# A change to a kernel

A Trainium2 kernel in raw Bass. Each change is traced through the code before it is run; then its result is given, and at the end why.

## The inputs

From the reference program:

~~~python
D_MODEL = 1024
BATCH = 1
SEQ = 256
DEPTH = 2
GRID_W = 64
CTX_LEN = 256
EPS = 1e-6
ROPE_THETA = 10000.0
NEG = -1e30
HEAD_DIM = 64
BLOCK = 128
WINDOW = 128
FOURIER_DIM = D_MODEL // 2
FOURIER_GROUPS = 4
FOURIER_GROUP_DIM = FOURIER_DIM // FOURIER_GROUPS
WIN_HEADS = (D_MODEL // 2) // HEAD_DIM
WIN_KV_HEADS = WIN_HEADS // 4
MIX_IN_DIM = FOURIER_DIM + (WIN_HEADS + 2 * WIN_KV_HEADS) * HEAD_DIM
DIFF_HEADS = D_MODEL // (2 * HEAD_DIM)
FFN_DIM = 2816
N_EXPERTS = 8
TOP_K = 2
EXPERT_DIM = 7 * D_MODEL // 2
kernel_name = "hybrid_fourier_window_diffattn_moe_dit"
_drawn_inputs = setup_inputs
def setup_inputs(seed: int = 0) -> dict:
    key = jax.random.key(seed)
    ks = jax.random.split(key, 20)
    n_even = (DEPTH + 1) // 2
    n_odd = DEPTH // 2
    f32 = jnp.float32
    def w(k, shape, fan_in, gain=1.0):
        return jax.random.normal(k, shape, f32) * (gain * fan_in ** -0.5)
    return {
        "x": jax.random.normal(ks[0], (BATCH, SEQ, D_MODEL), f32),
        "c": jax.random.normal(ks[1], (BATCH, D_MODEL), f32),
        "ctx": jax.random.normal(ks[2], (BATCH, CTX_LEN, D_MODEL), f32),
        "c_ctx": jax.random.normal(ks[3], (D_MODEL,), f32),
        "ada_w": w(ks[4], (DEPTH, D_MODEL, 6 * D_MODEL), D_MODEL, 0.5),
        "ada_b": 0.01 * jax.random.normal(ks[5], (DEPTH, 6 * D_MODEL), f32),
        "norm_g": 1.0 + 0.01 * jax.random.normal(ks[6], (DEPTH, 4, D_MODEL), f32),
        "mix_in_w": w(ks[7], (n_even, D_MODEL, MIX_IN_DIM), D_MODEL),
        "mix_out_w": w(ks[8], (n_even, D_MODEL, D_MODEL), D_MODEL),
        "win_sink": 0.5 * jax.random.normal(ks[9], (n_even, WIN_HEADS), f32),
        "diff_qkv_w": w(ks[10], (n_odd, D_MODEL, 3 * D_MODEL), D_MODEL),
        "diff_out_w": w(ks[11], (n_odd, D_MODEL, D_MODEL), D_MODEL),
        "diff_lambda": 0.1 * jax.random.normal(ks[12], (n_odd, 4, HEAD_DIM), f32),
        "diff_subln_g": 1.0 + 0.01 * jax.random.normal(ks[13], (n_odd, 2 * HEAD_DIM), f32),
        "ffn_in_w": w(ks[14], (n_even, D_MODEL, 2 * FFN_DIM), D_MODEL),
        "ffn_out_w": w(ks[15], (n_even, FFN_DIM, D_MODEL), FFN_DIM),
        "router_w": w(ks[16], (n_odd, D_MODEL, N_EXPERTS), D_MODEL),
        "expert_in_w": w(ks[17], (n_odd, N_EXPERTS, D_MODEL, 2 * EXPERT_DIM), D_MODEL),
        "expert_out_w": w(ks[18], (n_odd, N_EXPERTS, EXPERT_DIM, D_MODEL), EXPERT_DIM),
    }
def setup_inputs(seed=0):
    import zlib
    import numpy as np
    out = dict(_drawn_inputs(seed))
    spreads = {}
    factors = {'norm_g': 3.357, 'win_sink': 64.0, 'diff_subln_g': 26.904}
    for name, (base, spread) in spreads.items():
        noise = np.random.default_rng([zlib.crc32(name.encode()), seed]).standard_normal(out[name].shape)
        drawn = base * np.exp(spread * noise) if base else spread * noise
        out[name] = __import__('jax').numpy.asarray(drawn.astype(out[name].dtype))
    for name, factor in factors.items():
        out[name] = (out[name] * factor).astype(out[name].dtype)
    return out
~~~

## The kernel

This version passes the check below. Parts that the changes do not touch are left out, as marked.

~~~python
from contextlib import ExitStack
import math
import numpy as np
import concourse.bass as bass
from concourse import mybir
F32 = mybir.dt.float32
F32R = mybir.dt.float32r
I32 = mybir.dt.int32
ACT = mybir.ActivationFunctionType
ALU = mybir.AluOpType
AX_X = mybir.AxisListType.X
P = 128
D = 1024
DK = D // P
SEQ = 256
TILES = 4
XT = 2
# ... lines 18 to 20 left out
FFN = 2816
FG = FFN // 256
NE = 8
ED = 3584
# ... lines 25 to 30 left out
ADA_CH = 12
B_ADA0 = 0
B_MIXIN = 8
# ... lines 34 to 36 left out
B_FFNOUT = B_FFNIN + 2 * FG
B_QKV = B_FFNOUT + FG
B_ATT1 = B_QKV + 12
B_DOUT = B_ATT1 + 16
B_MOE = B_DOUT + 4
IN_BLOCKS = 4 * EJ
# ... lines 43 to 49 stand in the diff
T_ALL = T_MOE + 128 * 3 + 16
def constant_tables():
    t = np.zeros((P, T_ALL), np.float64)
    r = np.arange(P)
# ... lines 54 to 57 left out
    for tile in range(XT):
        tok = tile * P + r
        for axis, pos in enumerate((tok // 64, tok % 64)):
            ang = (pos[:, None].astype(np.float32) * inv[None, :]).astype(np.float64)
            at = T_ROPE + tile * 32 + axis * 16
# ... lines 63 to 79 left out
def backbone(nc, x, c, ctx_in, c_ctx, ada_w, ada_b, norm_g, mix_in_w, mix_out_w, win_sink, diff_qkv_w,
# ... lines 81 to 85 left out
    RES = sb("residual", [P, TILES, D])
# ... lines 87 to 89 left out
    ID = sb("ident", [P, P])
    CST = sb("cond_stationary", [P, DK, P], F32R)
    MROW = sb("mod_rows", [40, 2, P])
    COL = sb("mod_cols", [P, 40])
# ... lines 94 to 99 left out
    RSTD = sb("rstd", [P, 16])
# ... lines 101 to 112 left out
    LG = sb("logits", [P, 10, XT, NE])
# ... lines 114 to 121 left out
    HT, WORK, MODB, T2 = area(("h_t", [P, 2, DK, 512], F32R), ("work", [P, 12288], F32),
# ... lines 123 to 133 left out
    def act_split(part, k):
        return ASP[:, part, k, :] if k < 2 else HT[:, part, (k - 2) % 8, :]
# ... lines 136 to 155 left out
    ACTF = work(0, FFN // P, 512)
# ... lines 157 to 163 left out
    XN = {0: work(5120, TILES, D), 1: work(0, TILES, D), 2: work(4096, TILES, D)}
# ... lines 165 to 180 left out
    mod = nc.dram_tensor("mod_scratch", [2, 2, 6 * D], F32, kind="Internal").ap()
    ps = stack.enter_context(nc.psum_tensor("ps", [P, 8, 512], F32))
    def sem(name):
        return stack.enter_context(nc.semaphore(name))
# ... lines 185 to 208 stand in the diff
        return [(w[k0 * P:(k0 + 2) * P, 0:D].rearrange("(k p) n -> p k n", p=P), (2, D), 0, P)]
    def ada_chunk(q):
        w = ada_w[q // ADA_CH]
# ... lines 212 to 221 left out
    for n in range(2):
        blocks += cols512(mix_out_w[0], 0, 512 * n),
        src = mix_out_w[0, 512:1024, 512 * n:512 * n + 512].rearrange("(g j d) n -> g d j n", g=2, j=4)
# ... lines 225 to 261 left out
        if q < 4:
            return 2 * q + 2
        return (B_ATT0 + 2 * (q - 4) if q < 16 else B_ATT1 + 2 * (q - 16)) + 2
    def wait_stored(eng, n):
        eng.wait_ge(mod_stored[0], 16 * ((n - 3) // 2))
        eng.wait_ge(mod_stored[1], 16 * ((n - 4) // 2))
    UNIT_BANK = {0: ((1, 2, 3, 0), (4, 5, 6, 7)), 1: ((1, 2, 3, 0), (4, 5, 6, 7)), 2: ((1, 2, 3, 0), (2, 3, 6, 7))}
    block = stack.enter_context(nc.Block())
    @block.sync
    def _(sp):
        sp.dma_start(MROW[0:8, 0, :], c[0].rearrange("(k p) -> k p", p=P)).then_inc(crow_in, 16)
        sp.dma_start(MROW[8:16, 0, :], c_ctx.rearrange("(k p) -> k p", p=P)).then_inc(crow_in, 16)
        sp.dma_start(BI0, ada_b[0:1, 0:2048].broadcast_to([2, 2048])).then_inc(bias0_in, 16)
        sp.dma_start(ID[:], tables[:, T_ID:T_ID + P]).then_inc(crow_in, 16)
        for b, parts in enumerate(blocks):
            if b == 5:
                sp.dma_start(T2[:, 0:448], tables[:, T_TRI:T_TRI + 448]).then_inc(tab_in, 16)
                sp.dma_start(SINK[:], win_sink.broadcast_to([P, 8])).then_inc(tab_in, 16)
            if b == 8:
                sp.dma_start(DFT, tables[:, T_DFT:T_DFT + 1280]).then_inc(tab_in, 16)
                sp.dma_start(GSUB[:, 0:1], diff_subln_g.rearrange("a p -> p a")).then_inc(small_in, 16)
                sp.dma_start(RW[:], router_w[0].rearrange("(k p) e -> p k e", p=P)).then_inc(small_in, 16)
            if b >= RAW:
                sp.wait_ge(lo_done, b - RAW + 1)
            for src, dims, p0, pn in parts:
                sp.dma_start(slot_view(b % RAW, dims, p0, pn), src).then_inc(landed[b % RAW], 16)
            if b == 3:
                for t in range(TILES):
                    src = (x if t < XT else ctx_in)[0, (t % 2) * P:(t % 2 + 1) * P, :]
                    sp.dma_start(RES[:, t, :], src).then_inc(res_in, 16)
        def experts(rnd):
            with sp.Fori(0, NE) as e:
                for i in range(EB):
                    slot = (B_MOE + i) % RAW
                    sp.wait_ge(lo_done, moe_base(rnd) + e * EB + (i - RAW + 1))
                    if i < IN_BLOCKS:
                        j, k0 = i // 4, 2 * (i % 4)
                        for u in range(2):
                            src = expert_in_w[0, e, k0 * P:(k0 + 2) * P, ED * u + 512 * j:ED * u + 512 * j + 512]
                            sp.dma_start(slot_view(slot, (2, 2, 512, u), 0, P),
                                         src.rearrange("(k p) n -> p k n", p=P)).then_inc(landed[slot], 16)
                    else:
                        k0 = 2 * (i - IN_BLOCKS)
                        src = expert_out_w[0, e, k0 * P:(k0 + 2) * P, :].rearrange("(k p) n -> p k n", p=P)
# ... lines 306 to 312 left out
        for t in range(XT):
            sp.wait_ge(fin_rdy, t + 1)
            sp.dma_start(out[0, t * P:(t + 1) * P, :], RES[:, t, :]).then_inc(out_done, 16)
        sp.wait_ge(out_done, 16 * XT)
    @block.gpsimd
    def _(pool):
        def bias(q):
            if q > 4:
                pool.wait_ge(ada_row, q)
            src = ada_b[q // ADA_CH:q // ADA_CH + 1, 512 * (q % ADA_CH):512 * (q % ADA_CH) + 512]
            pool.dma_start(BI, src.broadcast_to([2, 512])).then_inc(bias_in, 16)
        links = [0]
        def row(q):
            hi, lo = ada_rows(q)
            pool.wait_ge(ada_shift, q + 1)
            pool.wait_ge(bias0_in, 16) if q < 4 else pool.wait_ge(bias_in, 16 * (q - 3))
            links[0] += 1
            pool.tensor_tensor(hi, hi, lo, ALU.add).then_inc(pool_chain, 1)
            pool.wait_ge(pool_chain, links[0])
            bias_row = BI0[:, 512 * q:512 * q + 512] if q < 4 else BI
            pool.tensor_tensor(hi, hi, bias_row, ALU.add).then_inc(ada_row, 1)
        def store(q):
            pool.wait_ge(ada_row, q + 1)
            dst = mod[q // ADA_CH, :, 512 * (q % ADA_CH):512 * (q % ADA_CH) + 512]
            pool.dma_start(dst, ada_rows(q)[0]).then_inc(mod_stored[q % 2], 16)
        def mod_rows(s):
# ... lines 339 to 345 stand in the diff
                pool.dma_start(MROW[16 * st:16 * st + 16, s % 2, :], src).then_inc(rows_in[s], 16)
        def gate_rows(p):
            layer, piece, gi = [(0, 2, 1), (0, 5, 3), (1, 2, 1), (1, 5, 3)][p]
            gb, ngb = POST[p][0], POST[p][1]
            for st in range(gb.shape[1]):
                src = mod[layer, st:st + 1, piece * D:(piece + 1) * D]
                pool.dma_start(gb[:, st, :], src.broadcast_to([P, D])).then_inc(gate_in, 16)
            pool.dma_start(ngb, norm_g[layer, gi:gi + 1, :].broadcast_to([P, D])).then_inc(gate_in, 16)
        bias(4)
        pool.dma_start(MROW[32:40, 0, :], norm_g[0, 0].rearrange("(k p) -> k p", p=P)).then_inc(rows_in[0], 16)
# ... lines 356 to 364 left out
        pool.wait_ge(pv_done, 8)
        gate_rows(0)
        pool.wait_ge(used, B_FFNOUT + 5)
        gate_rows(1)
        pool.wait_ge(used, B_QKV)
# ... lines 370 to 388 left out
    def _(act):
        at = [0]
# ... lines 391 to 407 left out
        def shift(q):
            act.wait_ge(used, ada_end(q))
            if 2 <= q < 6:
                act.wait_ge(row_tr, q - 1)
            elif q >= 6:
                act.wait_ge(mod_stored[q % 2], 16 * ((q - 4) // 2))
            hi, lo = ada_rows(q)
            act.activation(hi, ps[0:2, 7, :], ACT.Copy)
            act.activation(lo, ps[32:34, 7, :], ACT.Copy).then_inc(ada_shift, 1)
        def norm_hi(s, st):
            for u in range(4):
                n = 8 * s + 4 * st + u
                act.wait_ge(tf_ready, n + 1)
                act.activation(HT[:, 0, 2 * u:2 * u + 2, 256 * st:256 * st + 256],
                               TF[s][:, n % 2, :].rearrange("p (k t) -> p k t", k=2), ACT.Copy).then_inc(ht_hi, 1)
# ... lines 423 to 425 left out
        def xn(s, event_n, tiles):
            act.wait_ge(rstd_ready, event_n)
            for t in tiles:
                act.activation(XN[s][:, t, :], RES[:, t, :], ACT.Copy, scale=RSTD[:, 4 + t:5 + t]).then_inc(xn_ready, 1)
        def boundary(p, first):
            s = p + 1
            for st in range(2):
                tiles = (2 * st, 2 * st + 1)
                if st == 0:
                    hi_upto(first + 1)
                act.wait_ge(prod_done, p + 1) if st == 0 else act.wait_ge(used, first)
                square_products(p, tiles)
# ... lines 438 to 441 left out
                if st == 0:
                    hi_upto(first + 2)
                for t in tiles:
# ... lines 445 to 451 stand in the diff
            if k >= 10:
# ... lines 453 to 463 stand in the diff
        for q in range(4):
            hi_upto(2 * q + 1 + SPL)
            shift(q)
            hi_upto(2 * q + 2 + SPL)
            if q == 1:
                act.wait_ge(res_in, 64)
                for t in range(TILES):
                    square(RES[:, t, :], JUNK0, 4 + t)
                sqrt(4, 4)
            if q == 2:
                xn(0, 1, range(TILES))
        for st in range(2):
            norm_hi(0, st)
        hi_upto(B_MIXIN + 2 + SPL)
        act.wait_ge(used, B_MIXIN + 2)
        act.activation(F_N, ps[:, 0:4, :], ACT.Copy).then_inc(f_copied, 1)
        hi_upto(B_MIXIN + 4 + SPL)
        act.wait_ge(used, B_MIXIN + 4)
# ... lines 482 to 484 left out
        ins.then_inc(q_ctx, 1)
        hi_upto(B_MIXIN + 5 + SPL)
        act.wait_ge(used, B_MIXIN + 5)
# ... lines 488 to 502 left out
        for j in range(4):
            act.wait_ge(qk_tr, j + 2)
            act.activation(QT0[:, j, :], ps[:, (j + 1) % 4, :], ACT.Copy).then_inc(qk_evac, 1)
        def exps0(g):
            nk = 512 if g < 4 else 256
            act.wait_ge(negmax, g + 1)
            if g:
                act.wait_ge(p_tr, 4 * min(g, 4) + 2 * max(g - 4, 0))
# ... lines 511 to 513 left out
            act.activation(ES[:], TS[:], ACT.Exp).then_inc(exps, 1)
        exps0(0)
        qn = 4
        for g in range(8):
# ... lines 518 to 521 left out
            shift(qn)
            hi_upto(u + 2 + SPL)
            for c_ in range(nk // P):
                act.wait_ge(p_tr, base + c_ + 1)
                act.activation(PT0[:, c_, :], ps[:, 4 + c_ % 2, :],
# ... lines 527 to 536 stand in the diff
            kv, t = g % 2, g // 2
            act.activation(HT[HD * kv:HD * kv + HD, 0, 4:8, t * P:t * P + P],
                           ps[HD * kv:HD * kv + HD, 6, :].rearrange("p (j q) -> p j q", j=4),
                           ACT.Copy).then_inc(z_hi, 1)
        hi_upto(B_MIXOUT + 2 + SPL)
        boundary(0, B_FFNIN)
        for i in range(FG):
            if i == FG - 1:
# ... lines 545 to 547 left out
            if i < FG - 1:
                hi_upto(B_FFNIN + 2 * i + 2 + SPL)
            act.wait_ge(used, B_FFNIN + 2 * i + 2)
            if i:
# ... lines 552 to 560 stand in the diff
        def nat_evac_q(n):
            act.wait_ge(nat_tr, n + 1)
            b0 = 4 * (n % 2)
            if n < 2:
                act.activation(QT1[:, 4 * n:4 * n + 4, :],
                               ps[:, b0 + 2:b0 + 4, :].rearrange("p b (j t) -> p (b j) t", j=2),
                               ACT.Copy).then_inc(nat_evac, 1)
            else:
                act.activation(KT1[:, 4 * (n - 2):4 * (n - 2) + 4, :], ps[:, b0:b0 + 4, :],
                               ACT.Copy).then_inc(nat_evac, 1)
        for n in range(6):
# ... lines 572 to 576 left out
            act.wait_ge(used, B_QKV + 2 * n + 2)
            if n in (2, 3):
                act.wait_ge(nat_tr, n)
                act.activation(NAT[:, 2:4, :], ps[:, b0 + 2:b0 + 4, :], ACT.Copy).then_inc(nat_ctx, 1)
            if n >= 4:
                act.activation(V1[:, 0:2, 512 * (n - 4):512 * (n - 4) + 512], ps[:, b0:b0 + 2, :],
                               ACT.Copy).then_inc(v_even, 1)
        act.wait_ge(lam_dve, 1)
# ... lines 585 to 641 left out
        def experts(rnd):
# ... lines 643 to 652 left out
            def split(e, i):
                s = (B_MOE + i) % RAW
                act.wait_ge(landed[s], moe_landed(rnd, e, i))
                act.wait_ge(used, base + e * EB + (i - SPL + 1))
                act.activation(WHI[:, (B_MOE + i) % SPL, :], WRAW[:, s, :], ACT.Copy).then_inc(hi_done, 1)
# ... lines 658 to 698 left out
    def _(pe):
# ... lines 700 to 708 left out
        def ada(q, b):
            if q:
                pe.wait_ge(ada_shift, q)
            for h in range(2):
                pe.wait_ge(lo_done, b + h + 1)
# ... lines 714 to 717 left out
                                 h == 1 and k == 3 and w is WLO)
                ins.then_inc(used, 1)
        def norm_tr_stage(s, st):
            pe.wait_ge(xn_ready, 4 * s + 2 * st + 2)
            if st == 0 and s:
                pe.wait_ge(rows_in[s], 48)
                pe.transpose(ps[:, 0, 0:40], MROW[0:40, s % 2, :], ID[0:40, 0:40]).then_inc(cols_tr, 1)
            elif s == 0:
                pe.wait_ge(ada_shift, 4)
                pe.wait_ge(cols_read, 1)
            for u in range(4):
                if st == 0 and u == 3 and s:
                    pe.wait_ge(cols_read, s + 1)
                bank = UNIT_BANK[s][st][u]
                for k in range(2):
                    for t in range(2):
                        ins = pe.transpose(ps[:, bank, 256 * k + P * t:256 * k + P * t + P],
# ... lines 735 to 752 stand in the diff
                                         kk == 0, kk == 7)
                    if i == len(streams) - 1:
                        ins.then_inc(used, 1)
                    elif h == 1 and done:
                        ins.then_inc(prod_done, 1)
        pe.wait_ge(crow_silu, 1)
        pe.transpose(ps[:, 7, 0:16], MROW[0:16, 1, :], ID[0:16, 0:16]).then_inc(cond_tr, 1)
        pe.wait_ge(cond_lo, 1)
        def row_transposes(q):
            pe.wait_ge(ada_row, q + 1)
            for j in range(4):
                at = 2 * (4 * q + j)
                ins = pe.transpose(ps[:, 6, at:at + 2], ada_rows(q)[0][:, j * P:(j + 1) * P], ID[0:2, 0:2])
            ins.then_inc(row_tr, 1)
        for q in range(4):
            ada(q, 2 * q)
            if q:
                row_transposes(q - 1)
        pe.wait_ge(rows_in[0], 16)
# ... lines 772 to 780 stand in the diff
        pe.wait_ge(lo_done, b + 1)
        wh = WHI[:, b % SPL, :].rearrange("p (k n) -> p k n", k=8)
        wl = WLO[:, b % SPL, :].rearrange("p (k n) -> p k n", k=8)
        for t in range(TILES):
            for k in range(DK):
                ins = split3([ps[:, t, 0:256]], HT[:, 0, k, t * P:(t + 1) * P], HT[:, 1, k, t * P:(t + 1) * P],
                             [wh[:, k, :]], [wl[:, k, :]], k == 0, k == 7)
        ins.then_inc(used, 1)
        pe.wait_ge(tab_in, 48)
        pe.wait_ge(q_x, 1)
        pe.wait_ge(q_ctx, 1)
        for n in range(9):
            if n < 8:
                st, gr = n // 4, n % 4
                if n >= 2:
                    pe.wait_ge(at_ready, n - 1)
# ... lines 797 to 799 left out
                ins.then_inc(dft1, 1)
            if n >= 1:
                u = n - 1
                pe.wait_ge(at_ready, u + 1)
# ... lines 804 to 837 left out
        qn = 4
        trs = 0
        for g in range(8):
# ... lines 841 to 847 left out
            for c_ in range(nk):
                if trs + c_ >= 2:
                    n_before = (trs + c_) // 2
                    pe.wait_ge(pt_even if c_ % 2 == 0 else pt_odd, n_before)
                for j in range(4):
                    ins = pe.transpose(ps[:, 4 + c_ % 2, j * P:(j + 1) * P], PR0[:, j, c_ * P:(c_ + 1) * P], ID[:])
                ins.then_inc(p_tr, 1)
# ... lines 855 to 858 left out
            pe.wait_ge(z_lo, 8 + g)
            for c_ in range(nk):
                pe.wait_ge(pt_even if c_ % 2 == 0 else pt_odd, (trs - nk) // 2 + c_ // 2 + 1)
# ... lines 862 to 864 left out
            ins.then_inc(pv_done, 1)
        pe.wait_ge(z_lo, 16)
        linear(B_MIXOUT, HT, [range(4)], 0, step=2)
        linear(B_MIXOUT + 2, HT, [(0, 1), (2, 3)], 1, done=True, step=2)
        norm_tr_stage(1, 0)
        for i in range(FG):
            if i >= 2:
                pe.wait_ge(act_done, i - 1)
# ... lines 873 to 880 stand in the diff
                    wh = WHI[:, b % SPL, :].rearrange("p (k u n) -> p k u n", k=4, u=2)
# ... lines 882 to 889 stand in the diff
                                mm(o, wh[:, k, u, f * P:(f + 1) * P], HT[:, 0, kk, t0:t1], kk == 0, False)
                                mm(o, wh[:, k, u, f * P:(f + 1) * P], HT[:, 1, kk, t0:t1], False, False)
                                ins = mm(o, wl[:, k, u, f * P:(f + 1) * P], HT[:, 0, kk, t0:t1], False, kk == 7)
                    if part == len(parts) - 1:
                        ins.then_inc(used, 1)
        def second_product(m, tiles):
            b = B_FFNOUT + m
            pe.wait_ge(lo_done, b + 1)
            wh = WHI[:, b % SPL, :].rearrange("p (k n) -> p k n", k=4)
# ... lines 899 to 905 stand in the diff
                    ins = split3([ps[:, 2 * t + n, :] for n in range(2)], act_split(0, kk)[:, t * P:(t + 1) * P],
                                 act_split(1, kk)[:, t * P:(t + 1) * P], [wh[:, 2 * k + n, :] for n in range(2)],
                                 [wl[:, 2 * k + n, :] for n in range(2)], kk == 0, kk == 2 * FG - 1)
            return ins
        for m in range(FG - 2):
            second_product(m, range(4)).then_inc(used, 1)
        for st in range(2):
            for m in (FG - 2, FG - 1):
                ins = second_product(m, (2 * st, 2 * st + 1))
                if st == 1:
                    ins.then_inc(used, 1)
# ... lines 917 to 923 stand in the diff
                pe.wait_ge(nat_x, n + 1)
                for j in range(4):
                    for t in range(XT):
                        ins = pe.transpose(ps[:, b0 + 2 + j // 2, (j % 2) * 256 + t * P:(j % 2) * 256 + t * P + P],
                                           NAT[:, t, j * P:(j + 1) * P], ID[:])
            else:
                pe.wait_ge(nat_x, n + 1)
                pe.wait_ge(nat_ctx, n - 1)
                for j in range(4):
                    for t in range(TILES):
                        ins = pe.transpose(ps[:, b0 + j, t * P:(t + 1) * P], NAT[:, t, j * P:(j + 1) * P], ID[:])
            ins.then_inc(nat_tr, 1)
        for n in range(6):
# ... lines 937 to 946 stand in the diff
                pe.wait_ge(exps, 8 + g)
            else:
                pe.wait_ge(nat_evac, 4)
# ... lines 950 to 952 left out
            ins.then_inc(scores, 1)
        pe.wait_ge(v_even, 1)
        pe.wait_ge(v_odd, 1)
        scores1(0)
        pe.wait_ge(v_even, 2)
        pe.wait_ge(v_odd, 2)
        for g in range(8):
# ... lines 960 to 962 left out
            pe.wait_ge(prob_scaled, 8 + g + 1)
            for hb in range(2):
                if g:
                    pe.wait_ge(pt_even if hb == 0 else pt_odd, 12 + g)
# ... lines 967 to 990 left out
        linear(B_DOUT, ZT, [range(2)], 0, step=2)
# ... lines 992 to 1011 left out
        def experts(rnd):
# ... lines 1013 to 1028 left out
            with pe.Fori(0, NE) as e:
                J = EJ * NE * rnd + e * EJ
                for i in range(EB):
# ... lines 1032 to 1036 left out
                    if i < IN_BLOCKS:
# ... lines 1038 to 1041 left out
                        for k in range(2):
                            kk = 2 * (i % 4) + k
# ... lines 1044 to 1046 left out
                    else:
# ... lines 1048 to 1052 left out
                        for k in range(2):
                            kk = 2 * m + k
# ... lines 1055 to 1063 left out
                    if i == 12:
# ... lines 1065 to 1069 left out
                        ins.then_inc(ptt_ready, 1)
                    for j in range(EJ):
                        if i == 4 * j + 6:
                            pe.wait_ge(act_done, FG + J + (j + 1))
                            if j >= 1:
                                pe.wait_ge(act_lo, J + j)
                            for k in range(4):
                                ins = pe.transpose(ps[:, 6, k * P:(k + 1) * P], ACTN[:, j % 2, k * P:(k + 1) * P], ID[:])
                            ins.then_inc(tr_ready, 1)
                    if i == 32:
                        gather(9 * rnd + e + 2)
            pe.wait_ge(y_lo, 9 * rnd + 9)
            pe.wait_ge(gs_done, 9 * rnd + 9)
# ... lines 1083 to 1085 left out
        pe.wait_ge(flag_rdy, 1)
# ... lines 1087 to 1089 left out
        pe.end_ifs()
    @block.vector
    def _(dve):
        at = [0]
# ... lines 1094 to 1101 stand in the diff
                dve.tensor_tensor(WLO[:, b % SPL, :], WRAW[:, b % RAW, :], WHI[:, b % SPL, :].bitcast(F32),
                                  ALU.subtract).then_inc(lo_done, 1)
            at[0] = max(at[0], n)
        event, squared, rstds = [0], [0], [0]
        def rstd(c0, n, count, lk=link):
            ms, std, y0, y1 = (v[:, c0:c0 + n] for v in (MS, STD, Y0, Y1))
            lk(dve.tensor_scalar(ms, SS[:, c0:c0 + n], 1.0 / count, EPS, ALU.mult, ALU.add))
            dve.sem_inc(ms_ready, 1)
            event[0] += 1
            dve.wait_ge(std_ready, event[0])
            lk(dve.reciprocal(y0, std))
            lk(dve.tensor_tensor(y1, y0, y0, ALU.mult))
            lk(dve.tensor_tensor(y1, y1, ms, ALU.mult))
            lk(dve.tensor_scalar(y1, y1, -0.5, 1.5, ALU.mult, ALU.add))
            lk(dve.tensor_tensor(RSTD[:, c0:c0 + n], y0, y1, ALU.mult))
        def wait_squares(n):
            squared[0] += n
            dve.wait_ge(sq_done, squared[0])
        def modulate(s, st):
            if st == 0:
                if s == 0:
                    dve.wait_ge(row_tr, 4)
                    link(dve.tensor_copy(COL[:, 0:32].rearrange("p (s m) -> p s m", s=2),
                                         ps[:, 6, 0:32].rearrange("p (m s) -> p s m", s=2)))
                    dve.wait_ge(cols_tr, 1)
                    link(dve.tensor_copy(COL[:, 32:40], ps[:, 5, 0:8]))
                else:
                    dve.wait_ge(cols_tr, s + 1)
                    link(dve.tensor_copy(COL[:], ps[:, 0, 0:40]))
                dve.sem_inc(cols_read, 1)
                for i in range(2):
                    ins = dve.scalar_tensor_tensor(out=ACOL[:, i, :], in0=COL[:, 16 * i + 8:16 * i + 16], scalar=1.0,
                                                   in1=COL[:, 32:40], op0=ALU.add, op1=ALU.mult)
                link(ins)
            def low(u):
                n = 8 * s + 4 * st + u
                dve.wait_ge(ht_hi, n + 1)
                cols = slice(256 * st, 256 * st + 256)
                dve.tensor_tensor(HT[:, 1, 2 * u:2 * u + 2, cols], TF[s][:, n % 2, :].rearrange("p (k t) -> p k t", k=2),
                                  HT[:, 0, 2 * u:2 * u + 2, cols].bitcast(F32), ALU.subtract).then_inc(ht_lo, 1)
            for u in range(4):
                n = 8 * s + 4 * st + u
                dve.wait_ge(norm_tr, n + 1)
                if n % 8 >= 2:
                    dve.wait_ge(ht_lo, n - 1)
# ... lines 1147 to 1151 left out
                ins.then_inc(tf_ready, 1)
# ... lines 1153 to 1155 left out
        def gates(p, count):
            gb, ngb = POST[p][0], POST[p][1]
            dve.wait_ge(gate_in, count)
            for st in range(gb.shape[1]):
                link(dve.tensor_tensor(gb[:, st, :], gb[:, st, :], ngb, ALU.mult))
        def update(p, t):
# ... lines 1162 to 1166 left out
            dve.sem_inc(post_done, 1)
        def boundary(p, first, count):
# ... lines 1169 to 1171 left out
            for st in range(2):
# ... lines 1173 to 1175 left out
                    update(p, t)
                if st == 0:
                    lo_upto(first + 2)
# ... lines 1179 to 1192 stand in the diff
            r5 = rot.rearrange("p (h a s d) -> p h a s d", a=2, s=2, d=16)
            def tab(kind):
                v = ROPE[:, 64 * kind + 32 * tile:64 * kind + 32 * tile + 32].rearrange("p (a d) -> p a d", a=2)
                return v.unsqueeze(1).broadcast_to([P, heads, 2, 16])
            for s_ in range(2):
                dve.tensor_tensor(d5[:, :, :, s_, :], s5[:, :, :, s_, :], tab(0), ALU.mult)
            dve.tensor_tensor(r5[:, :, :, 0, :], s5[:, :, :, 1, :], tab(2), ALU.mult)
            link(dve.tensor_tensor(r5[:, :, :, 1, :], s5[:, :, :, 0, :], tab(1), ALU.mult))
# ... lines 1201 to 1207 left out
        dve.wait_ge(cond_hi, 1)
        dve.tensor_tensor(CST[:, :, 32:34], ps[:, 7, 0:16].rearrange("p (s k) -> p k s", s=2),
                          CST[:, :, 0:2].bitcast(F32), ALU.subtract).then_inc(cond_lo, 1)
# ... lines 1211 to 1217 left out
        for st in range(2):
# ... lines 1219 to 1244 left out
        for g in range(8):
# ... lines 1246 to 1253 left out
            ins.then_inc(prob_scaled, 1)
# ... lines 1255 to 1259 left out
            dve.wait_ge(z_hi, 8 + g + 1)
            rows, cols = slice(HD * kv, HD * kv + HD), slice(t * P, t * P + P)
            dve.tensor_tensor(HT[rows, 1, 4:8, cols], ps[rows, 6, :].rearrange("p (j q) -> p j q", j=4),
                              HT[rows, 0, 4:8, cols].bitcast(F32), ALU.subtract).then_inc(z_lo, 1)
        lo_upto(B_MIXOUT + 2 + SPL)
        boundary(0, B_FFNIN, 48)
        for i in range(FG):
            if i == FG - 1:
# ... lines 1268 to 1270 left out
            if i < FG - 1:
                lo_upto(B_FFNIN + 2 * i + 2 + SPL)
            dve.wait_ge(silu_done, i + 1)
# ... lines 1274 to 1282 stand in the diff
        dve.wait_ge(rope_in, 16)
        for n in range(6):
            b0 = 4 * (n % 2)
            lo_upto(B_QKV + 2 * n + 1 + SPL)
            lo_upto(B_QKV + 2 * n + 2 + SPL)
            dve.wait_ge(used, B_QKV + 2 * n + 2)
            if n < 4:
                if n:
                    dve.wait_ge(nat_tr, n)
                for t in range(XT):
                    rotate(NAT[:, t, :], ps[:, b0 + t, :], t, 8, ROT1)
                dve.sem_inc(nat_x, 1)
            else:
                dve.tensor_copy(V1[:, 2:4, 512 * (n - 4):512 * (n - 4) + 512],
                                ps[:, b0 + 2:b0 + 4, :]).then_inc(v_odd, 1)
        dve.wait_ge(lam_in, 16)
# ... lines 1299 to 1303 left out
        dve.sem_inc(lam_dve, 1)
        dve.wait_ge(lam_exp, 1)
# ... lines 1306 to 1343 left out
        for b in range(4):
            dve.wait_ge(z_hi, 16 + b + 1)
            dve.scalar_tensor_tensor(out=ZT[:, 1, 2 * b:2 * b + 2, :],
                                     in0=ps[:, b, :].rearrange("p (h t) -> p h t", h=2), scalar=GSUB[:, 1:2],
                                     in1=ZT[:, 0, 2 * b:2 * b + 2, :].bitcast(F32), op0=ALU.mult,
                                     op1=ALU.subtract).then_inc(z_lo, 1)
        lo_upto(B_DOUT + 2 + SPL)
        gates(2, 128)
        dve.wait_ge(moe_in, 48)
        link(dve.scalar_tensor_tensor(out=SCB, in0=SCB, scalar=1.0, in1=NGB, op0=ALU.add, op1=ALU.mult))
# ... lines 1354 to 1359 left out
        for t in range(XT):
            link(dve.scalar_tensor_tensor(out=HN[:, t, :], in0=RES[:, t, :], scalar=RSTD[:, 4 + t:5 + t], in1=SCB,
                                          op0=ALU.mult, op1=ALU.mult))
            dve.tensor_tensor(HN[:, t, :], HN[:, t, :], SHB, ALU.add).then_inc(hn_done, 1)
        lo_upto(B_MOE + SPL)
        dve.wait_ge(logits_rdy, 1)
# ... lines 1366 to 1372 stand in the diff
        link(dve.tensor_copy(L, ps[:, 4, 0:16].rearrange("p (t e) -> p t e", t=2)))
        def first_max(lg, m, i_, oh):
            link(dve.tensor_reduce(m, lg, AX_X, ALU.max))
            link(dve.tensor_tensor(EQ, lg, m.broadcast_to(wide), ALU.is_equal))
            link(dve.tensor_tensor(CD, EQ, io8, ALU.mult))
            link(dve.tensor_reduce(i_, CD, AX_X, ALU.min))
            link(dve.tensor_tensor(oh, io8, i_.broadcast_to(wide), ALU.is_equal))
        first_max(L, M1, I1, O1)
        link(dve.scalar_tensor_tensor(out=L2, in0=O1, scalar=NEG, in1=L, op0=ALU.mult, op1=ALU.add))
        first_max(L2, M2, I2, O2)
        link(dve.tensor_tensor(AS, O1, O2, ALU.add))
        dve.sem_inc(assign_rdy, 1)
        link(dve.tensor_tensor(DF, M2, M1, ALU.subtract))
        dve.sem_inc(d_ready, 1)
# ... lines 1387 to 1395 stand in the diff
        link(dve.tensor_copy(PA[:, 0:NE, 0, :], ps[:, 5, 0:16].rearrange("p (t e) -> p e t", t=2)))
        link(dve.tensor_copy(PA[:, 0:NE, 1, :], AS.rearrange("p t e -> p e t")))
        def overflow_flag():
            link(dve.tensor_reduce(GT[:, 0, :], ps[:, 5, 16:24], AX_X, ALU.max))
            link(dve.tensor_scalar(GT[:, 0, :], GT[:, 0, :], float(P), None, ALU.is_gt))
            link(dve.tensor_copy(CNT[0:1, 0:1], GT[0:1, 0, :]))
            dve.sem_inc(flag_rdy, 1)
        def experts(rnd):
            base = moe_base(rnd)
            n0 = 9 * rnd
            def onehot(src, n):
                dve.tensor_copy(CUR[:], src).then_inc(cur_done, 1)
                dve.wait_ge(cur_done, n)
# ... lines 1409 to 1411 left out
                ins.then_inc(onehot_rdy, 1)
            def hte(n):
                dve.wait_ge(hte_hi, n)
                dve.tensor_tensor(HTE[:, 1, :, :], ps[:, 2:4, :].rearrange("p b (k s) -> p (b k) s", k=4),
                                  HTE[:, 0, :, :].bitcast(F32), ALU.subtract).then_inc(hte_lo, 1)
            def ylo(n):
                dve.wait_ge(y_hi, n)
# ... lines 1419 to 1439 left out
            def split(e, i):
                slot = (B_MOE + i) % SPL
                dve.wait_ge(hi_done, base + e * EB + (i + 1))
                dve.tensor_tensor(WLO[:, slot, :], WRAW[:, (B_MOE + i) % RAW, :], WHI[:, slot, :].bitcast(F32),
                                  ALU.subtract).then_inc(lo_done, 1)
# ... lines 1445 to 1532 left out
~~~

## The check

Each version is built for the chip and then run in the instruction-level simulator with its race detector on. The run must end, and the outputs must be finite and agree with the reference within bounds. A version can fail by a data race, a semaphore race, a deadlock, NaN or inf, wrong values, a read of memory that it has not written, or a refusal by the build. The simulator fills memory that was never written with NaN and refuses most reads of bytes that still belong to an earlier tile.

## Change 1, to the kernel above

~~~diff
--- before.py
+++ after.py
@@ -43,7 +43,7 @@
 OUT_BLOCKS = ED // 256
 EB = IN_BLOCKS + OUT_BLOCKS
 assert EB % RAW == 0 and EB % SPL == 0
-ASP_AHEAD = 2
+SPLIT_AHEAD = 2
 ATT0_CHUNKS = [2, 2, 2, 2, 1, 1, 1, 1]
 T_ID, T_TRI, T_ROPE, T_DFT = 0, 128, 384, 576
 T_MOE = T_DFT + 1280
@@ -185,24 +185,104 @@
     rows_in = [sem(f"rows_in{i}") for i in range(3)]
     mod_stored = [sem(f"mod_stored{i}") for i in range(2)]
     landed = [sem(f"landed{i}") for i in range(RAW)]
-    (hi_done, lo_done, used, res_in, tab_in, crow_in, crow_silu, cond_tr, cond_hi, cond_lo,
-     ada_shift, ada_row, bias_in, cols_read, prod_done, rstd_ready, row_tr, pool_chain, tm_in, rope_in, bias0_in, cols_tr, ms_ready, std_ready, xn_ready, norm_tr,
-     tf_ready, ht_hi, ht_lo, dch, f_copied, q_ctx, kv_ctx, kv_x, q_x, qk_tr, qk_evac, dft1, at_ready, dft2,
-     z_hi, z_lo, scores, negmax, exps, prob_scaled, p_tr, pt_even, pt_odd, pv_done, sq_done, gate_in,
-     post_done, silu_done, act_done, asp_hi, asp_lo, asp_half, nat_ctx, nat_x, nat_tr, nat_evac, v_even,
-     v_odd, small_in, lam_dve, lam_exp, o_raw, o_norm, o_tr, lam_in, hn_done, h_tr, h_evac, logits_rdy, d_ready, e_ready,
-     assign_rdy, pos_rdy, flag_rdy, onehot_rdy, gather_rdy, hte_hi, hte_lo, tr_ready, act_hi, act_lo,
-     y_hi, y_lo, ptt_ready, pt_done, gs_done, comb_rdy, acc_done, cur_done, fin_chain, out_done,
-     fin_rdy, moe_in) = [sem(n) for n in (
-        "hi_done lo_done used res_in tab_in crow_in crow_silu cond_tr cond_hi cond_lo "
-        "ada_shift ada_row bias_in cols_read prod_done rstd_ready row_tr pool_chain tm_in rope_in bias0_in cols_tr ms_ready std_ready xn_ready norm_tr "
-        "tf_ready ht_hi ht_lo dch f_copied q_ctx kv_ctx kv_x q_x qk_tr qk_evac dft1 at_ready dft2 "
-        "z_hi z_lo scores negmax exps prob_scaled p_tr pt_even pt_odd pv_done sq_done gate_in "
-        "post_done silu_done act_done asp_hi asp_lo asp_half nat_ctx nat_x nat_tr nat_evac v_even "
-        "v_odd small_in lam_dve lam_exp o_raw o_norm o_tr lam_in hn_done h_tr h_evac logits_rdy d_ready e_ready "
-        "assign_rdy pos_rdy flag_rdy onehot_rdy gather_rdy hte_hi hte_lo tr_ready act_hi act_lo "
-        "y_hi y_lo ptt_ready pt_done gs_done comb_rdy acc_done cur_done fin_chain out_done "
-        "fin_rdy moe_in").split()]
+    hi_done = sem("hi_done")
+    lo_done = sem("lo_done")
+    used = sem("used")
+    res_in = sem("res_in")
+    tab_in = sem("tab_in")
+    rope_in = sem("rope_in")
+    crow_in = sem("crow_in")
+    small_in = sem("small_in")
+    bias0_in = sem("bias0_in")
+    bias_in = sem("bias_in")
+    gate_in = sem("gate_in")
+    lam_in = sem("lam_in")
+    moe_in = sem("moe_in")
+    tm_in = sem("tm_in")
+    out_done = sem("out_done")
+    crow_silu = sem("crow_silu")
+    cond_tr = sem("cond_tr")
+    cond_hi = sem("cond_hi")
+    cond_lo = sem("cond_lo")
+    ada_shift = sem("ada_shift")
+    pool_chain = sem("pool_chain")
+    ada_row = sem("ada_row")
+    row_tr = sem("row_tr")
+    cols_tr = sem("cols_tr")
+    cols_read = sem("cols_read")
+    sq_done = sem("sq_done")
+    ms_ready = sem("ms_ready")
+    std_ready = sem("std_ready")
+    rstd_ready = sem("rstd_ready")
+    xn_ready = sem("xn_ready")
+    norm_tr = sem("norm_tr")
+    tf_ready = sem("tf_ready")
+    ht_hi = sem("ht_hi")
+    ht_lo = sem("ht_lo")
+    prod_done = sem("prod_done")
+    post_done = sem("post_done")
+    dve_chain = sem("dve_chain")
+    f_copied = sem("f_copied")
+    q_ctx = sem("q_ctx")
+    q_x = sem("q_x")
+    kv_ctx = sem("kv_ctx")
+    kv_x = sem("kv_x")
+    qk_tr = sem("qk_tr")
+    qk_evac = sem("qk_evac")
+    dft1 = sem("dft1")
+    at_ready = sem("at_ready")
+    dft2 = sem("dft2")
+    z_hi = sem("z_hi")
+    z_lo = sem("z_lo")
+    scores = sem("scores")
+    negmax = sem("negmax")
+    exps = sem("exps")
+    prob_scaled = sem("prob_scaled")
+    p_tr = sem("p_tr")
+    pt_even = sem("pt_even")
+    pt_odd = sem("pt_odd")
+    pv_done = sem("pv_done")
+    silu_done = sem("silu_done")
+    act_done = sem("act_done")
+    hidden_hi = sem("hidden_hi")
+    hidden_lo = sem("hidden_lo")
+    nat_x = sem("nat_x")
+    nat_ctx = sem("nat_ctx")
+    nat_tr = sem("nat_tr")
+    nat_evac = sem("nat_evac")
+    v_even = sem("v_even")
+    v_odd = sem("v_odd")
+    lam_dve = sem("lam_dve")
+    lam_exp = sem("lam_exp")
+    o_raw = sem("o_raw")
+    o_norm = sem("o_norm")
+    o_tr = sem("o_tr")
+    hn_done = sem("hn_done")
+    h_tr = sem("h_tr")
+    h_evac = sem("h_evac")
+    logits_rdy = sem("logits_rdy")
+    assign_rdy = sem("assign_rdy")
+    d_ready = sem("d_ready")
+    e_ready = sem("e_ready")
+    pos_rdy = sem("pos_rdy")
+    flag_rdy = sem("flag_rdy")
+    cur_done = sem("cur_done")
+    onehot_rdy = sem("onehot_rdy")
+    gather_rdy = sem("gather_rdy")
+    hte_hi = sem("hte_hi")
+    hte_lo = sem("hte_lo")
+    tr_ready = sem("tr_ready")
+    act_hi = sem("act_hi")
+    act_lo = sem("act_lo")
+    ptt_ready = sem("ptt_ready")
+    pt_done = sem("pt_done")
+    gs_done = sem("gs_done")
+    y_hi = sem("y_hi")
+    y_lo = sem("y_lo")
+    comb_rdy = sem("comb_rdy")
+    acc_done = sem("acc_done")
+    fin_chain = sem("fin_chain")
+    fin_rdy = sem("fin_rdy")
     def cols512(w, k0, c0):
         return [(w[k0 * P:(k0 + 4) * P, c0:c0 + 512].rearrange("(k p) n -> p k n", p=P), (4, 512), 0, P)]
     def rows256(w, k0):
@@ -339,7 +419,8 @@
             layer, piece, gi = [None, (0, 3, 2), (1, 0, 0)][s]
             if s == 2:
                 pool.wait_ge(cols_tr, 1)
-            pool.dma_start(MROW[32:40, s % 2, :], norm_g[layer, gi].rearrange("(k p) -> k p", p=P)).then_inc(rows_in[s], 16)
+            src = norm_g[layer, gi].rearrange("(k p) -> k p", p=P)
+            pool.dma_start(MROW[32:40, s % 2, :], src).then_inc(rows_in[s], 16)
             wait_stored(pool, 16)
             for st in range(2):
                 src = mod[layer, st, piece * D:(piece + 2) * D].rearrange("(k p) -> k p", p=P)
@@ -445,7 +526,7 @@
                     act.wait_ge(post_done, 4 * p + t + 1)
                     square(RES[:, t, :], POST[p][3], 4 + t)
                 sqrt(4 + 2 * st, 2)
-                xn(s, 2 * p + st + 2, tiles)
+                xn(s, 2 * p + st + 2, tiles[:1])
             norm_hi(s, 1)
         def act_hi_part(k):
             act.wait_ge(act_done, k // 2 + 1)
@@ -453,11 +534,11 @@
                 act.wait_ge(used, B_FFNOUT + (k - 8) // 2 + 1)
             elif k >= 2:
                 act.wait_ge(used, B_FFNOUT)
-            act.activation(act_split(0, k), ACTF[:, k, :], ACT.Copy).then_inc(asp_hi, 1)
+            act.activation(act_split(0, k), ACTF[:, k, :], ACT.Copy).then_inc(hidden_hi, 1)
         act.wait_ge(crow_in, 48)
         act.activation(MROW[0:16, 1, :], MROW[0:16, 0, :], ACT.Silu).then_inc(crow_silu, 1)
         act.wait_ge(cond_tr, 1)
-        act.wait_ge(dch, 1)
+        act.wait_ge(dve_chain, 1)
         act.activation(CST[:, :, 0:2], ps[:, 7, 0:16].rearrange("p (s k) -> p k s", s=2),
                        ACT.Copy).then_inc(cond_hi, 1)
         hi_upto(SPL)
@@ -527,10 +608,10 @@
                                ACT.Copy).then_inc(pt_even if c_ % 2 == 0 else pt_odd, 1)
             if ATT0_CHUNKS[g] == 2:
                 hi_upto(u + 3 + SPL)
+                shift(qn + 1)
             if g < 7:
                 exps0(g + 1)
             if ATT0_CHUNKS[g] == 2:
-                shift(qn + 1)
                 hi_upto(u + 4 + SPL)
             qn += ATT0_CHUNKS[g]
             act.wait_ge(pv_done, g + 1)
@@ -552,9 +633,9 @@
                 act.wait_ge(act_done, i)
             b0 = 4 * (i % 2)
             act.activation(SILF, ps[:, b0:b0 + 2, :], ACT.Silu).then_inc(silu_done, 1)
-        for m in range(-ASP_AHEAD, FG - 2 + 1):
+        for m in range(-SPLIT_AHEAD, FG - 2 + 1):
             hi_upto(B_FFNOUT + m + SPL)
-            for k in range(2 * (m + ASP_AHEAD), 2 * (m + ASP_AHEAD) + 2):
+            for k in range(2 * (m + SPLIT_AHEAD), 2 * (m + SPLIT_AHEAD) + 2):
                 if 2 <= k < 2 * FG:
                     act_hi_part(k)
         boundary(1, B_QKV)
@@ -735,18 +816,18 @@
                                            XN[s][:, 2 * st + t, (2 * u + k) * P:(2 * u + k + 1) * P], ID[:])
                 ins.then_inc(norm_tr, 1)
         def linear(b, src, streams, banks, before=None, done=None, between=None,
-                   step=1):
+                   at=5, step=1):
             for i, tiles in enumerate(streams):
-                if before:
-                    before(i)
                 for h in range(2):
                     pe.wait_ge(lo_done, b + h + 1)
                     wh = WHI[:, (b + h) % SPL, :].rearrange("p (k n) -> p k n", k=4)
                     wl = WLO[:, (b + h) % SPL, :].rearrange("p (k n) -> p k n", k=4)
                     for k in range(4):
                         kk = 4 * h + k
-                        if between and i == 0 and kk == 5:
+                        if between and i == 0 and kk == at:
                             between()
+                        if before:
+                            before(i, kk)
                         for t in tiles:
                             ins = split3([ps[:, banks + step * t, :]], src[:, 0, kk, t * P:(t + 1) * P],
                                          src[:, 1, kk, t * P:(t + 1) * P], [wh[:, k, :]], [wl[:, k, :]],
@@ -772,9 +853,10 @@
         pe.transpose(ps[:, 5, 0:8], MROW[32:40, 0, :], ID[32:40, 32:40]).then_inc(cols_tr, 1)
         row_transposes(3)
         def wait_ht(s):
-            return lambda st: pe.wait_ge(ht_lo, 8 * s + 4 * st + 4)
+            return lambda st, kk: pe.wait_ge(ht_lo, 8 * s + 4 * st + kk // 2 + 1)
         norm_tr_stage(0, 0)
-        linear(B_MIXIN, HT, [(0, 1), (2, 3)], 0, before=wait_ht(0), between=lambda: norm_tr_stage(0, 1))
+        linear(B_MIXIN, HT, [(0, 1), (2, 3)], 0, before=wait_ht(0), between=lambda: norm_tr_stage(0, 1),
+               at=2)
         linear(B_MIXIN + 2, HT, [range(4)], 4)
         pe.wait_ge(f_copied, 1)
         b = B_MIXIN + 4
@@ -873,8 +955,8 @@
             b0 = 4 * (i % 2)
             parts = ((0, 256), (256, 512)) if i == 0 else ((0, 512),)
             for part, (t0, t1) in enumerate(parts):
-                if i == 0:
-                    wait_ht(1)(part)
+                if part == 1:
+                    norm_tr_stage(1, 1)
                 for h in range(2):
                     b = B_FFNIN + 2 * i + h
                     pe.wait_ge(lo_done, b + 1)
@@ -882,8 +964,8 @@
                     wl = WLO[:, b % SPL, :].rearrange("p (k u n) -> p k u n", k=4, u=2)
                     for k in range(4):
                         kk = 4 * h + k
-                        if i == 0 and part == 0 and kk == 5:
-                            norm_tr_stage(1, 1)
+                        if i == 0:
+                            wait_ht(1)(part, kk)
                         for u in range(2):
                             for f in range(2):
                                 o = ps[:, b0 + 2 * u + f, t0:t1]
@@ -899,7 +981,7 @@
             wl = WLO[:, b % SPL, :].rearrange("p (k n) -> p k n", k=4)
             for k in range(2):
                 kk = 2 * m + k
-                pe.wait_ge(asp_lo, kk + 1)
+                pe.wait_ge(hidden_lo, kk + 1)
                 for t in (2, 3, 0, 1) if kk == 0 else tiles:
                     if kk == 0 and t == 0:
                         pe.wait_ge(act_done, FG)
@@ -917,7 +999,6 @@
             if st == 0:
                 ins.then_inc(prod_done, 1)
         norm_tr_stage(2, 0)
-        wait_ht(2)(0)
         def nat_transposes(n):
             b0 = 4 * (n % 2)
             if n < 2:
@@ -937,10 +1018,12 @@
             if n >= 2:
                 pe.wait_ge(nat_evac, n - 1)
             between = (lambda: nat_transposes(n - 1)) if 1 <= n <= 4 else None
-            linear(B_QKV + 2 * n, HT, [range(2) if n < 2 else range(4)], 4 * (n % 2), between=between)
+            if n == 2:
+                wait_ht(2)(1, DK - 1)
+            linear(B_QKV + 2 * n, HT, [range(2) if n < 2 else range(4)], 4 * (n % 2), between=between,
+                   before=wait_ht(2) if n == 0 else None)
             if n == 0:
                 norm_tr_stage(2, 1)
-                wait_ht(2)(1)
         def scores1(g):
             t, hp = g // 4, g % 4
             if g:
@@ -1094,8 +1177,8 @@
         links = [0]
         def link(ins):
             links[0] += 1
-            ins.then_inc(dch, 1)
-            dve.wait_ge(dch, links[0])
+            ins.then_inc(dve_chain, 1)
+            dve.wait_ge(dve_chain, links[0])
         def lo_upto(n):
             for b in range(at[0], min(n, B_MOE + SPL)):
                 dve.wait_ge(hi_done, b + 1)
@@ -1179,14 +1262,17 @@
                 wait_squares(2)
                 rstd(4 + 2 * st, 2, D)
                 dve.sem_inc(rstd_ready, 1)
+                t = 2 * st + 1
+                dve.tensor_scalar(XN[s][:, t, :], RES[:, t, :], RSTD[:, 4 + t:5 + t], None,
+                                  ALU.mult).then_inc(xn_ready, 1)
                 modulate(s, st)
                 if st == 0:
                     lo_upto(first + SPL)
         def act_lo_part(k):
-            dve.wait_ge(asp_hi, k + 1)
+            dve.wait_ge(hidden_hi, k + 1)
             dve.wait_ge(act_done, k // 2 + 1)
             dve.tensor_tensor(act_split(1, k), ACTF[:, k, :], act_split(0, k).bitcast(F32),
-                              ALU.subtract).then_inc(asp_lo, 1)
+                              ALU.subtract).then_inc(hidden_lo, 1)
         def rotate(dst, src, tile, heads, rot, end=None):
             d5 = dst.rearrange("p (h a s d) -> p h a s d", a=2, s=2, d=16)
             s5 = src.rearrange("p (h a s d) -> p h a s d", a=2, s=2, d=16)
@@ -1274,9 +1360,9 @@
             b0 = 4 * (i % 2)
             dve.tensor_tensor(ACTF[:, 2 * i:2 * i + 2, :], SILF, ps[:, b0 + 2:b0 + 4, :],
                               ALU.mult).then_inc(act_done, 1)
-        for m in range(-ASP_AHEAD, FG - 2 + 1):
+        for m in range(-SPLIT_AHEAD, FG - 2 + 1):
             lo_upto(B_FFNOUT + m + SPL)
-            for k in range(2 * (m + ASP_AHEAD), 2 * (m + ASP_AHEAD) + 2):
+            for k in range(2 * (m + SPLIT_AHEAD), 2 * (m + SPLIT_AHEAD) + 2):
                 if 2 <= k < 2 * FG:
                     act_lo_part(k)
         boundary(1, B_QKV, 96)
@@ -1366,7 +1452,7 @@
         dve.wait_ge(tm_in, 16)
         L, EQ, CD, O1, L2, O2, AS = (LG[:, n, :, :] for n in range(7))
         M1, M2, I1, I2 = (LG[:, 7, :, 2 * n:2 * n + 1] for n in range(4))
-        GT, GA, EB_ = LG[:, 8, :, 0:1], LG[:, 8, :, 1:2], LG[:, 8, :, 2:3]
+        GT, GA, GB = LG[:, 8, :, 0:1], LG[:, 8, :, 1:2], LG[:, 8, :, 2:3]
         EX, DF = LG[:, 9, :, 0:1], LG[:, 9, :, 1:2]
         io8 = IOTA8.rearrange("p (t e) -> p t e", t=2)
         wide = [P, XT, NE]
@@ -1387,9 +1473,9 @@
         dve.wait_ge(e_ready, 1)
         link(dve.tensor_scalar(GT, EX, 1.0, None, ALU.add))
         link(dve.reciprocal(GA, GT))
-        link(dve.tensor_tensor(EB_, GA, EX, ALU.mult))
+        link(dve.tensor_tensor(GB, GA, EX, ALU.mult))
         link(dve.tensor_tensor(EQ, O1, GA.broadcast_to(wide), ALU.mult))
-        link(dve.tensor_tensor(CD, O2, EB_.broadcast_to(wide), ALU.mult))
+        link(dve.tensor_tensor(CD, O2, GB.broadcast_to(wide), ALU.mult))
         link(dve.tensor_tensor(G9[:], EQ, CD, ALU.add))
         link(dve.memset(PA[:], 0.0))
         dve.wait_ge(pos_rdy, 1)
~~~

### Trace

1. Hunks in order.
- `ASP_AHEAD` becomes `SPLIT_AHEAD`. The semaphore tuple becomes single `sem(...)` lines; `dch`, `asp_hi`, `asp_lo` are renamed `dve_chain`, `hidden_hi`, `hidden_lo`, and `asp_half` is dropped.
- `mod_rows`: the DMA source gets a name.
- ACT boundary: `xn(s, ..., tiles[:1])`, one XN tile instead of two.
- ACT renames; `shift(qn + 1)` moves ahead of `exps0(g + 1)`.
- PE `linear`: `before(i, kk)` runs per k, and a new parameter `at` places `between`.
- `wait_ht` takes `kk`: threshold `8*s + 4*st + kk//2 + 1`. The mixer passes `at=2`.
- First FFN product: `norm_tr_stage(1, 1)` moves to the start of part 1, with `wait_ht` per `kk`.
- QKV: the stage-0 wait goes into `linear`, and the stage-1 wait moves to n == 2.
- DVE: it now writes XN tile `2*st+1` and increments `xn_ready`; renames; `EB_` becomes `GB`.

2. Renames. Does a printed line still use an old name? `link` uses `dve_chain`, the ACT conditioning wait uses `dve_chain`, the splits use `hidden_hi` and `hidden_lo`, and `second_product` waits on `hidden_lo`. `asp_half` appears in no printed use. All other tuple names reappear, `rope_in`, `moe_in` and `fin_chain` included. Omitted lines between hunks cannot be searched; nothing printed is left dangling. `GB` replaces each printed `EB_`.

3. XN split over two engines. Can `xn_ready` reach its threshold without the right tiles? For s=1, st=0 PE waits for 4+0+2 = 6. The first four increments come from `xn(0, 1, range(TILES))`. The next are ACT's tile 0 and DVE's tile 1, in either order, and both are needed for 6. ACT's tile 2 needs the second `rstd_ready` of this boundary. DVE gives that only after `modulate(s, 0)`, which waits on `norm_tr`, and PE raises that after its wait for 6. No foreign increment can fill the count; for s=2, 10 and 12 work alike.

4. Legality and ordering of the new DVE write. `dve.tensor_scalar(XN[s][:, t, :], RES[:, t, :], RSTD[:, 4 + t:5 + t], None, ALU.mult)` has an fp32 tensor and a [P, 1] scalar, all in SBUF, which VectorE accepts. RSTD is written through `lk(...)`, which waits for completion, so the same-engine hazard is covered. RES was read by ACT's squares, for which `wait_squares(2)` waited. XN[2] is work 4096..8192; tile 1 is 5120..6144, which is ACTF k=10 and 11. Its readers are ACT's hi splits, covered since DVE waited on `hidden_hi`, and DVE's own earlier lo splits. Other tenants of the area are in omitted lines.

5. Moved `shift(qn + 1)`. It waits for `used >= ada_end(qn+1)`. For g=0, qn=4 this is `B_ATT0 + 4`, with the hi splits for `u + 3 + SPL` issued before it. PV for g needs only the probability copies ACT has already issued and `z_lo` for g-1. The PE lines placing `ada` and the next scores are omitted, so no cycle can be shown there and none is inferred.

6. Per-k waits: data side. `kk` 0 and 1 need unit 0 of HT, threshold 8s+4st+1; 2 and 3 need unit 1, threshold +2; 6 and 7 need +4. Each unit writes HT rows 2u and 2u+1, so the HT reads are covered.

7. Per-k waits: PSUM side. The old full wait of +4 had a second effect: every unit's transpose bank had been read by DVE before products overwrote it. Does any other wait keep that? `UNIT_BANK[1][0] = (1, 2, 3, 0)`: unit 0 in bank 1, unit 1 in bank 2, unit 2 in bank 3, unit 3 in bank 0. FFN i=0 has `b0 = 0` and `o = ps[:, b0 + 2 * u + f, t0:t1]`, so kk=0 writes columns 0:256 of banks 0, 1, 2, 3 with `kk == 0` as the start flag. Its only norm wait is now `ht_lo >= 8+0+0+1 = 9`, unit 0 alone.

8. When does DVE consume unit 3? In `modulate`, n=11 first passes `wait_ge(norm_tr, 12)` and then, as 11 % 8 = 3, `wait_ge(ht_lo, 10)`; only after that can it read the bank into `TF[s][:, 1, :]`, since that slot is reused from unit 1. Unit 2, n=10, waits for `ht_lo >= 9`. So at the moment PE is released at 9, DVE is itself only released to begin unit 2, and unit 3 needs 10. The reading instruction is in omitted lines, but it fills TF between these waits and `tf_ready`, and TF is what ACT and `low` consume.

9. Could `lo_done` hold PE back? PE needs `lo_done >= B_FFNIN + 1`. DVE's boundary runs `lo_upto(first + 2)` at st == 0 before `rstd` and `modulate`, so that count is met earlier. No closing there. PE's transposes precede the matmuls in its order, so PE writes bank 0 over unit 3 while DVE still has to read it. This is a write against an unordered read, and also TensorE writing a bank that VectorE may be reading, which the Trainium skill's PSUM page says the hardware does not arbitrate.

10. The same at s=0, earlier. `linear(B_MIXIN, ..., 0)` with tiles (0, 1) writes banks 0 and 1 at kk=0 after `ht_lo >= 1`. Unit 3 sits in bank 0 and its TF needs `ht_lo >= 2`. `at=2` only inserts `norm_tr_stage(0, 1)` in banks 4..7. Whether a `lo_done` wait happens to hold PE there depends on DVE lines left out; ACT's hi splits run to `8 + SPL` before, so it seems unlikely. QKV n=0 writes banks 0 and 1 after 17, with unit 3 in bank 0: the same shape.

11. Later QKV waits. `wait_ht(2)(1, DK - 1)` = 16+4+3+1 = 24, before n=2 reads tiles 2 and 3. During n=1, `nat_transposes(0)` writes banks 2 and 3, used by stage (2, 1), but it waits on `nat_x >= 1`, which DVE raises after its boundary. Closed.

12. Weighing. The XN split, renames and QKV stage-1 move hold. The finer `wait_ht` guards HT only and drops the release of the transpose banks: bank 0 is overwritten at kk=0 while unit 3 is unread, with the order provably absent in the FFN and likely absent earlier in the mixer. There is no cycle, since DVE does not wait on the products there. Values would also be wrong, but the race detector should report first. The forecast is a data race in PSUM.

Verdict before the run: it fails with a data race (chance of passing: 4 in 100).

### Result

The version failed with a data race.

~~~text
PsumBankConflict: PSUM bank conflict (core 0): DVE READ(ps) and the earlier PE WRITE(ps) both use PSUM bank 0, partitions 0-31, and nothing orders them: the earlier instruction is PE instruction #107 and engine DVE is only synchronized with PE instructions through #98.
Prior Instruction I-3697 :  PE Matmult out=[dt.float32@ps_set:[[4096, 128], [1, 512]]] in=[dt.float32r@w_hi_set+4608:[[6144, 128], [1, 512]], dt.float32r@h_t_set+4608:[[8192, 128], [1, 128]]] start_tensor_calc=False stop_tensor_calc=False tile_size=(128, 128) tile_position=(0, 0) 
Current Instruction I-9416 : DVE TensorScalarPtr wait:S[ht_lo]>=2 out=[dt.float32@work_set+512:[[12288, 128], [1, 256]]] in=[dt.float32@ps_set:[[4096, 128], [1, 256]], dt.float32@scale_cols_set+6:[[16, 128], [1, 1]], dt.float32@mod_cols_set+6:[[40, 128], [1, 1]]] op0=AluOpType.mult reverse0=False op1=AluOpType.add reverse1=False apply_transpose=False is_tensor_scalar_addr=False is_scalar_tensor_tensor=False is_tensor_tensor_scan=False negate_second_output=False 
~~~

## Trying a fix

Step 10 found this. The DVE read waits on `ht_lo` >= 2, so it is unit 3 at s=0; PE instruction #107 already wrote bank 0. PE's first product needs `tf_ready` >= 8s+4, proof that every stage-0 bank was read; `wait_ht` serves the FFN and QKV too.

~~~diff
--- before.py
+++ after.py
@@ -854,5 +854,9 @@
         row_transposes(3)
         def wait_ht(s):
-            return lambda st, kk: pe.wait_ge(ht_lo, 8 * s + 4 * st + kk // 2 + 1)
+            def wait(st, kk):
+                if st == 0 and kk == 0:
+                    pe.wait_ge(tf_ready, 8 * s + 4)
+                pe.wait_ge(ht_lo, 8 * s + 4 * st + kk // 2 + 1)
+            return wait
         norm_tr_stage(0, 0)
         linear(B_MIXIN, HT, [(0, 1), (2, 3)], 0, before=wait_ht(0), between=lambda: norm_tr_stage(0, 1),
~~~

Counts 4, 12 and 20 of `tf_ready` follow unit 3's bank reads, and need only transposes PE has issued, so no cycle arises. Stage-1 banks are released by the `ht_lo` waits of 8, 16 and 24, or by `nat_x`. The per-k HT waits stay. The remaining risk is a hidden fault in the moved `shift(qn + 1)` or in a left-out user of the work area that the DVE-written XN tile overlays. Passing is likely. Chance of passing: 86 in 100.

The patched version passed the check.

The pass confirms that waiting for `tf_ready` at the first product ends the reported conflict; the patched version was not run on a chip. The patch cures the fault: unit 3, the last read, lies in bank 0, which every guarded product writes at kk = 0. It gives up starting on unit 0 alone, while the finer HT waits stay. A wait for `ht_lo` 8s+4 at kk = 0 would serve too. No run tested the FFN and QKV uses alone.

## Why change 1 failed

The deciding rule is the Trainium skill's PSUM page: two engines that use one bank and quadrant must be ordered, whatever the addresses. Before the change the full `ht_lo` wait of 8s+4 did that as a side effect, since all four units had been read by then.

A chip could be harmed: that page describes a collision error and wrong data where the accesses overlap, and a start matmul that runs first overwrites the unread transposes.

The trace in hindsight. Steps 7, 8 and 10 decided it, and step 10 named the pair that the run reported. The FFN pair of steps 7 to 9 (9 against 10) recounts correctly but comes later and was not reached. Step 10's doubt about `lo_done` in the mixer is settled: nothing ordered the pair. Its QKV case, 17 with unit 3 in bank 0, also recounts and is covered in the patched version by `tf_ready` >= 20. Steps 4, 5 and 10 rested partly on left-out lines; the patched version keeps the XN split and the moved `shift`, and passes.

To carry over. When a wait on a derived buffer is split into finer thresholds, check what else the full wait ordered: here, that the transposes' PSUM banks had been read before the product's first matmul wrote them.
